# A change to a kernel

A Trainium2 kernel in raw Bass. Each change is traced through the code before it is run; then its result is given, and at the end why.

## The inputs

From the reference program:

~~~python
D_MODEL = 1024
BATCH = 1
SEQ = 512
DEPTH = 4
N_MIXERS = 3
N_A = (DEPTH + 2) // 3
N_B = (DEPTH + 1) // 3
N_C = DEPTH // 3
RMS_EPS = 1e-6
LN_EPS = 1e-5
ROPE_THETA = 10000.0
D_FF = -(-8 * D_MODEL // (3 * 256)) * 256
GM_CHUNK = 128
GM_WIDTH = 2 * D_MODEL
GM_GROUPS = 8
NSA_HEADS = 16
NSA_KV_GROUPS = 4
NSA_HPG = NSA_HEADS // NSA_KV_GROUPS
NSA_HEAD_DIM = D_MODEL // NSA_HEADS
NSA_KV = NSA_KV_GROUPS * NSA_HEAD_DIM
CMP_LEN = 32
CMP_STRIDE = 16
CMP_HIDDEN = 4 * NSA_HEAD_DIM
SEL_LEN = 64
N_SELECT = 8
WIN = 512
NSA_Q_BLOCK = 64
NSA_IN = NSA_HEADS * NSA_HEAD_DIM + 6 * NSA_KV + 3 * NSA_HEADS
RET_HEADS = 4
RET_QK_DIM = D_MODEL // RET_HEADS
RET_V_DIM = 2 * RET_QK_DIM
RET_CHUNK = 128
RET_IN = 2 * RET_HEADS * RET_QK_DIM + 2 * RET_HEADS * RET_V_DIM
kernel_name = "hybrid_gmlp_nsa_retention_trunk"
_drawn_inputs = setup_inputs
def setup_inputs(seed: int = 0) -> dict:
    key = jax.random.key(seed)
    ks = jax.random.split(key, 24)
    f32 = jnp.float32
    def dense(k, shape, fan_in):
        return jax.random.normal(k, shape, f32) * (fan_in ** -0.5)
    def gain(k, shape):
        return 1.0 + 0.05 * jax.random.normal(k, shape, f32)
    x = jax.random.normal(ks[0], (BATCH, SEQ, D_MODEL), f32)
    offs = jax.random.randint(ks[1], (BATCH, 1), 0, 4096, dtype=jnp.int32)
    positions = (offs + jnp.arange(SEQ, dtype=jnp.int32)[None, :]).astype(jnp.int32)
    return {
        "x": x,
        "positions": positions,
        "norm_g": gain(ks[2], (DEPTH, 4, D_MODEL)),
        "ffn_w_gate": dense(ks[3], (DEPTH, D_MODEL, D_FF), D_MODEL),
        "ffn_w_up": dense(ks[4], (DEPTH, D_MODEL, D_FF), D_MODEL),
        "ffn_w_down": dense(ks[5], (DEPTH, D_FF, D_MODEL), D_FF),
        "gm_w_in": dense(ks[6], (N_A, D_MODEL, 2 * GM_WIDTH), D_MODEL),
        "gm_ln_g": gain(ks[7], (N_A, GM_WIDTH)),
        "gm_ln_b": 0.02 * jax.random.normal(ks[8], (N_A, GM_WIDTH), f32),
        "gm_w_s": dense(ks[9], (N_A, GM_GROUPS, GM_CHUNK, GM_CHUNK), GM_CHUNK),
        "gm_b_s": 1.0 + 0.1 * jax.random.normal(ks[10], (N_A, GM_GROUPS, GM_CHUNK), f32),
        "gm_w_out": dense(ks[11], (N_A, GM_WIDTH, D_MODEL), GM_WIDTH),
        "nsa_w_in": dense(ks[12], (N_B, D_MODEL, NSA_IN), D_MODEL),
        "nsa_cmp_pe": 0.1 * jax.random.normal(ks[13], (N_B, 2, CMP_LEN, NSA_HEAD_DIM), f32),
        "nsa_cmp_w1": dense(ks[14], (N_B, 2, CMP_LEN * NSA_HEAD_DIM, CMP_HIDDEN), CMP_LEN * NSA_HEAD_DIM),
        "nsa_cmp_w2": dense(ks[15], (N_B, 2, CMP_HIDDEN, NSA_HEAD_DIM), CMP_HIDDEN),
        "nsa_w_out": dense(ks[16], (N_B, NSA_HEADS * NSA_HEAD_DIM, D_MODEL), NSA_HEADS * NSA_HEAD_DIM),
        "ret_w_in": dense(ks[17], (N_C, D_MODEL, RET_IN), D_MODEL),
        "ret_gn_g": gain(ks[18], (N_C, RET_HEADS * RET_V_DIM)),
        "ret_w_out": dense(ks[19], (N_C, RET_HEADS * RET_V_DIM, D_MODEL), RET_HEADS * RET_V_DIM),
    }
def setup_inputs(seed=0):
    import zlib
    import numpy as np
    out = dict(_drawn_inputs(seed))
    spreads = {}
    factors = {'gm_ln_b': 4.012}
    for name, (base, spread) in spreads.items():
        noise = np.random.default_rng([zlib.crc32(name.encode()), seed]).standard_normal(out[name].shape)
        drawn = base * np.exp(spread * noise) if base else spread * noise
        out[name] = __import__('jax').numpy.asarray(drawn.astype(out[name].dtype))
    for name, factor in factors.items():
        out[name] = (out[name] * factor).astype(out[name].dtype)
    return out
~~~

## The kernel

This version passes the check below. Parts that the changes do not touch are left out, as marked.

~~~python
from contextlib import ExitStack
import numpy as np
import concourse.bass as bass
from concourse import mybir
P = 128
SEQ = 512
D_MODEL = 1024
DT = D_MODEL // P
CH = SEQ // P
D_FF = 2816
FT = D_FF // P
KMAX = 8
# ... lines 13 to 80 left out
def half(hf):
    return slice(HALF * hf, HALF * hf + HALF)
# ... lines 83 to 89 left out
def plan(layers):
# ... lines 91 to 93 left out
    for layer in layers:
        kind = layer % 3
        L = {"layer": layer, "kind": kind, "z": z[kind]}
        z[kind] += 1
        L["b_in"] = b
# ... lines 99 to 114 left out
def build(nc, x, positions, norm_g, ffn_w_gate, ffn_w_up, ffn_w_down,
# ... lines 116 to 120 left out
    with ctx:
# ... lines 122 to 138 left out
        work = place("work", [P, 6, SEQ])
        off_sq = at[0]
        sq = place("sq", [P, 2, SEQ])
        SS = place("SS", [P, SEQ])
        R = place("R", [P, SEQ])
        ones = place("ones", [P, P])
# ... lines 145 to 230 left out
        st = psum("st", 2)
# ... lines 232 to 235 left out
        names = """id_in params params_b cols_done gain_ready ones_ready x_in_a x_in_c x_in_b x_tr h_init
            half_done f_sq7 f_left f_all h_part stat_r
            hi_done lo_done unit_done acc_free f_sq ss_sum stat_f stat_h stat_rd root_done r_ready
            r4_ready r_spread f_scaled h_new a_hi_done h_sq a_lo_done
# ... lines 240 to 251 left out
        (id_in, params, params_b, cols_done, gain_ready, ones_ready, x_in_a, x_in_c, x_in_b, x_tr, h_init,
         half_done, f_sq7, f_left, f_all, h_part, stat_r,
         hi_done, lo_done, unit_done, acc_free, f_sq, ss_sum, stat_f, stat_h, stat_rd, root_done, r_ready,
         r4_ready, r_spread, f_scaled, h_new, a_hi_done, h_sq, a_lo_done,
         silu_done, hid_mul, hid_hi_done, hid_lo_done,
         v_mm, gelu_done, v_stat, v_agg, var_rd, var_root, rstd_ready,
         ws_in, bs_in, ws_masked, ws_tr, ws_t_done, ws_sum_mm, ws_sum_done,
         vn_done, mix_done, bt_done, xb_done, pm_done, g_hi_done, g_lo_done,
         freq_in, pos_in, tab_moved, tab_in, trig_step, trig_ready, sin_done, rope_out, rv_tr, rv_done, rs_done, ro_done,
         o_sum, r_mean_mm, r_mu_ready, ro_cen, ro_sq, ro_csum, r_var_mm, r_var_rd, r_root, r_sd_ready, ry_done, rg_done, y_hi_done, y_lo_done,
         n_tab_in, n_zero, rot_even, rot_odd, rope_t, n_rope, kd_dup, kc_done, kc_half, nv_tr, nv_done, sig_done, gt_done, mask_r,
         stg_ready, cmp_mm, h1_done, kcmp_mm, kcmp_x, kcmp_rot, kcmp_done, vcmp_mm, vblk_done,
         sc_even, sc_odd, sm_done, pexp, pc_done, pc_tr, pc_t, pvc_mm, ocmp_done, dve_step,
         s_mm, max_done, exp_done, t_mm, pt_done, pv_mm, rs_inv, spread_mm, spread_done, o_rd, o_add, o_hi_done, o_lo_done,
         y_tr, y_sb, stored) = [s[n] for n in names]
        def tile(ap, k):
            return ap[k] if isinstance(ap, list) else ap[:, k, :]
        def wide(w, slot):
            return w[:, slot, :, :].rearrange("p (a b) m -> p a (b m)", a=2)
        def into_gmlp(b):
            return b % 2 == 0 and b < N_BOUND and PL[b // 2]["kind"] == 0
        def stage_start(b):
            if b == N_BOUND:
                return N_UNITS, N_OUTS
            L = PL[b // 2]
            return (L["n_in"], L["o_in"]) if b % 2 == 0 else (L["n_up"], L["o_up"])
        def last_tile_units(b):
            return 3 if b % 2 == 0 else {0: 2, 1: 1, 2: 2}[PL[b // 2]["kind"]]
        def rotary_after(b):
            if b % 2 or b == 0 or b == N_BOUND or PL[b // 2]["kind"] == 0:
                return None
            return PL[b // 2]
        def step_of(b, hf, t):
            return 2 * DT * b + DT * hf + t + 1
        def scaled(t):
            return work[:, 4 + t % 4 // 2, half(t % 2)]
# ... lines 288 to 294 stand in the diff
            return 3 * i if c == CH - 1 else (20 + c + i) % BANKS
        def step_bank(s):
            return st[:, :, :] if s % 2 == 0 else acc[:, 1:3, :]
# ... lines 298 to 304 stand in the diff
            def load(n, slot, src, kt):
                wait(sp, lo_done, n - SLOTS + 1)
                sp.dma_start(w_raw[:, slot, 0:kt, :], src.rearrange("(k p) m -> p k m", p=P)).then_inc(loaded[slot], 16)
            def stream(n0, iters, U, src, kts, peel_first=0):
                def step(i):
                    for j in range(U):
                        load(i * U + (n0 + j), (n0 + j) % SLOTS, src(i, j), kts[j % len(kts)])
                loop(sp, iters, step, peel_first)
            def cols(w, r0, r1, c):
                return w[r0:r1, c:c + P] if isinstance(c, int) else w[r0:r1, bass.ds(c, P)]
            sp.dma_start(rows[:, :], norm_g.rearrange("l n (t p) -> (l n t) p", p=P)).then_inc(params, 16)
            def other_rows():
                sp.wait_ge(cols_done, 1)
                sp.dma_start(rows[0:32, :], gm_ln_g.rearrange("z (t p) -> (z t) p", p=P)).then_inc(params_b, 16)
                sp.dma_start(rows[32:64, :], gm_ln_b.rearrange("z (t p) -> (z t) p", p=P)).then_inc(params_b, 16)
                sp.dma_start(rows[64:80, :], ret_gn_g.rearrange("z (t p) -> (z t) p", p=P)).then_inc(params_b, 16)
                sp.dma_start(rows[80:112, :], nsa_cmp_pe[0].rearrange("b (j l) d -> (b j) (l d)", l=2)).then_inc(params_b, 16)
            for L in PL:
                l, z = L["layer"], L["z"]
                first = 1 if L["n_in"] == 0 else 0
                if L["kind"] == 0:
                    for j in range(16):
                        n, grp, kq = L["n_in"] + j, j // 4, j % 4
                        wait(sp, lo_done, n - SLOTS + 1)
                        if n == 2:
                            sp.wait_ge(x_in_a, 16 * CH // 2)
                        sp.dma_start(wide(w_raw, n % SLOTS),
                                     gm_w_in[z, 2 * P * kq:2 * P * (kq + 1), GM_WIDTH + VAL_W * grp:GM_WIDTH + VAL_W * (grp + 1)]
                                     .rearrange("(k p) m -> p k m", p=P)).then_inc(loaded[n % SLOTS], 16)
# ... lines 334 to 340 stand in the diff
                    for j in range(16):
                        load(L["n_in"] + 16 + j, (L["n_in"] + 16 + j) % SLOTS, cols(gm_w_in[z], 0, D_MODEL, j * P), DT)
                    stream(L["n_out"], 2, 8,
                           lambda i, j: cols(gm_w_out[z], (j % 2) * 1024, (j % 2) * 1024 + 1024, i * (4 * P) + (j // 2) * P), TWO)
                if L["kind"] == 1:
                    def partner(u):
                        earlier = [w for w in range(u) if NSA_UNITS[w][1] in ROPED and w % 2 == u % 2]
                        sp.wait_ge(acc_free, L["o_in"] + u + 1)
                        if earlier:
                            sp.wait_ge(n_rope, nth(earlier[-1], ROPED) + 1)
                        for quarter in range(4):
                            to, of = 32 * quarter, 32 * (quarter ^ 1)
                            sp.dma_start(work[to:to + 32, 4 + u % 2, :], work[of:of + 32, u % 2, :]).then_inc([rot_even, rot_odd][u % 2], 16)
                    for u, (c0, _) in enumerate(NSA_UNITS):
                        if u >= 7 and NSA_UNITS[u - 7][1] in ROPED:
                            partner(u - 7)
                        load(L["n_in"] + u, (L["n_in"] + u) % SLOTS, nsa_w_in[z, :, c0:c0 + P], DT)
                        if u in W1_WITH:
                            part = W1_WITH.index(u)
                            rows_of = slice(part % 2 * 1024, part % 2 * 1024 + 1024)
                            sp.dma_start(w1_of[part][:, :, :], nsa_cmp_w1[z, part // 2, rows_of, :]
                                         .rearrange("(j p) n -> p j n", p=P)).then_inc(w1_in[part], 16)
                        if u == ENTRY + 1:
                            sp.wait_ge(a_lo_done, 2 * DT * (L["b_in"] + 1))
                            sp.dma_start(perm[:, :], c_perm).then_inc(n_tab_in, 16)
                            sp.dma_start(causal[:, :], c_causal).then_inc(n_tab_in, 16)
                            sp.dma_start(cmp_bias[:, :, :], c_cmp_bias).then_inc(n_tab_in, 16)
                            sp.dma_start(cmp_keep[:, :, :], c_cmp_keep).then_inc(n_tab_in, 16)
                            for br in range(2):
                                for side in range(2 - br):
                                    sp.dma_start(w2[:, br, :, side * HD:(side + 1) * HD],
                                                 nsa_cmp_w2[z, br].rearrange("(k p) n -> p k n", p=P)).then_inc(n_tab_in, 16)
                    for u in range(len(NSA_UNITS) - 7, len(NSA_UNITS)):
# ... lines 374 to 385 left out
                stream(L["n_down"], 2, 12,
                       lambda i, j: cols(ffn_w_down[l], (j % 3) * 1024, min((j % 3) * 1024 + 1024, D_FF), i * (4 * P) + (j // 3) * P), THREE)
            for c in range(CH):
                sp.wait_ge(y_sb, 2 * (c + 1))
                sp.dma_start(out[0, c * P:(c + 1) * P, :], y_tok[:, c, :]).then_inc(stored, 16)
            sp.wait_ge(stored, 16 * CH)
        @block.tensor
        def _(pe):
            def product(o_bank, lhs_hi, lhs_lo, rhs_hi, rhs_lo, start, stop):
                pe.matmul(o_bank, lhs_hi, rhs_hi, start=start, stop=False)
                pe.matmul(o_bank, lhs_hi, rhs_lo, start=False, stop=False)
                return pe.matmul(o_bank, lhs_lo, rhs_hi, start=False, stop=stop)
            def entry(b):
                n0, o0 = stage_start(b)
                units = [((n0 + j) % SLOTS, (o0 + j) % BANKS) for j in range(ENTRY)]
                wait(pe, acc_free, o0 + ENTRY - BANKS)
                def products(hf, k, of):
                    pe.wait_ge(a_hi_done, step_of(b, hf, k))
                    for j in of:
                        slot, bank = units[j]
                        if hf == 0 and k == 0:
                            pe.wait_ge(lo_done, n0 + j + 1)
                        pe.matmul(acc[:, bank, half(hf)], w_hi[:, slot, k, :], a_hi[:, k, half(hf)], start=k == 0, stop=False)
                        pe.matmul(acc[:, bank, half(hf)], w_lo[:, slot, k, :], a_hi[:, k, half(hf)], start=False, stop=False)
                    pe.wait_ge(a_lo_done, step_of(b, hf, k))
                    for j in of:
                        slot, bank = units[j]
                        last = pe.matmul(acc[:, bank, half(hf)], w_hi[:, slot, k, :], a_lo[:, k, half(hf)], start=False, stop=k == DT - 1)
                        if hf == 1 and k == DT - 1:
                            last.then_inc(unit_done, 1)
                for hf in range(2):
                    for k in range(DT):
                        products(hf, k, range(ENTRY - 1 if hf == 0 and k < 2 else ENTRY))
# ... lines 419 to 426 stand in the diff
                            f_roots(b, 1)
                slot, bank = (n0 + ENTRY) % SLOTS, (o0 + ENTRY) % BANKS
                pe.wait_ge(lo_done, n0 + ENTRY + 1)
                wait(pe, acc_free, o0 + ENTRY - BANKS + 1)
                wait(pe, f_scaled, 2 * DT * b)
# ... lines 432 to 440 stand in the diff
                b, n0, o0 = L["b_in"], L["n_in"], L["o_in"]
                def piece_of(c, k, w, a, start, stop):
                    return pe.matmul(acc[:, (o0 + c) % BANKS, :], a[:, k, c * P:(c + 1) * P], wide(w, (n0 + k // 2) % SLOTS)[:, k % 2, :],
                                     start=start, stop=stop)
                wait(pe, acc_free, o0 - 1)
                for hf in range(2):
                    tiles = (0, 1) if hf == 0 else (2,)
                    for k in range(DT):
                        if hf == 0 and k % 2 == 0:
                            pe.wait_ge(lo_done, n0 + k // 2 + 1)
                        pe.wait_ge(a_hi_done, step_of(b, hf, k))
                        for c in tiles:
                            piece_of(c, k, w_hi, a_hi, k == 0, False)
                            piece_of(c, k, w_lo, a_hi, False, False)
                        pe.wait_ge(a_lo_done, step_of(b, hf, k))
                        for c in tiles:
# ... lines 457 to 466 stand in the diff
                            f_sums(b, 1)
                        if hf == 0 and b and k == 6:
                            f_roots(b, 1)
                if not b:
                    pe.wait_ge(params_b, 64)
                    pe.wait_ge(h_init, 8)
                    pe.transpose(tr[:, 0, 0:112], rows[0:112, :], ident[0:112, 0:112]).then_inc(cols_done, 1)
                wait(pe, acc_free, o0)
                wait(pe, f_scaled, 2 * DT * b)
                for k in range(DT):
                    piece_of(3, k, w_hi, a_hi, k == 0, False)
                    piece_of(3, k, w_lo, a_hi, False, False)
# ... lines 479 to 487 stand in the diff
                for c in range(CH):
                    total = pe.matmul(tr[:, 1, CH + c:CH + c + 1], work[:, 2, c * P:(c + 1) * P], ones[:, 0:1], start=True, stop=True)
                total.then_inc(stat_r, 1)
            def h_spread(b):
                pe.wait_ge(r4_ready, 3 * b + 1)
                if not b:
                    pe.wait_ge(gain_ready, 2)
# ... lines 495 to 504 stand in the diff
                for c in chunks_of(hf):
                    last = pe.matmul(tr[:, 1, c:c + 1], SS[:, c * P:(c + 1) * P], ones[:, 0:1], start=True, stop=True)
                last.then_inc(stat_f, 1)
            def f_rows(b, hf):
                return st[:, 1, half(0)] if hf == 0 else acc[:, (stage_start(b)[1] - 1) % BANKS, half(1)]
            def f_roots(b, hf):
                pe.wait_ge(r4_ready, 3 * b - 1 + hf)
                for i, c in enumerate(chunks_of(hf)):
                    last = pe.transpose(f_rows(b, hf)[:, i * P:(i + 1) * P], r4[:, c:c + 1].broadcast_to([P, P]), ident[:, :])
                last.then_inc(r_spread, 1)
            def tail(b, kts, rhs_hi, rhs_lo):
                n0, o0 = stage_start(b)
                n7, G = n0 - len(kts), len(kts)
                steps = [(t, k) for t in range(G) for k in range(kts[t])]
                for hf in range(2):
                    dst = acc[:, (o0 - 1) % BANKS, half(0)] if hf == 0 else tr[:, 0, half(1)]
                    for kk, (t, k) in enumerate(steps):
                        slot = (n7 + t) % SLOTS
                        if hf == 0 and k == 0:
                            pe.wait_ge(lo_done, n7 + t + 1)
                            if t == 0:
                                wait(pe, acc_free, o0 - BANKS)
                        last = product(dst, w_hi[:, slot, k, :], w_lo[:, slot, k, :], tile(rhs_hi, kk)[:, half(hf)], rhs_lo[:, kk, half(hf)],
                                       kk == 0, kk == len(steps) - 1)
                        if hf == 1:
                            if k == kts[t] - 1:
                                last.then_inc(unit_done, 1)
                            if kk == 4:
                                f_sums(b, 0)
                            if kk == 7:
                                f_roots(b, 0)
                    if hf == 0:
                        last.then_inc(half_done, 1)
# ... lines 538 to 540 left out
            def x_transposes(hf, pair):
                if pair == 0:
                    pe.wait_ge(x_in_b if hf else x_in_a, 16 * CH // 2)
                if pair == 2 and not hf:
                    pe.wait_ge(x_in_c, 16 * CH // 2)
                if hf:
                    pe.wait_ge(h_init, [1, 2, 4, 4][pair])
                for t in range(2):
                    for i, c in enumerate(chunks_of(hf)):
                        last = pe.transpose(x_bank(hf, pair)[:, t * HALF + i * P:t * HALF + (i + 1) * P],
                                            x_tok[:, c, (2 * pair + t) * P:(2 * pair + t + 1) * P], ident[:, :])
# ... lines 552 to 594 left out
            def gmlp(L):
# ... lines 596 to 598 left out
                for grp in range(1, VAL_GROUPS):
                    for kq in range(4):
                        n = n0 + 4 * grp + kq
                        pe.wait_ge(lo_done, n + 1)
                        for c in range(CH):
                            if kq == 0:
                                pe.wait_ge(gelu_done, 2 * M * z + 4 * (grp - 1) + c + 1)
# ... lines 606 to 612 left out
                    if grp == 1:
# ... lines 614 to 617 left out
                    if grp == 2:
                        pe.wait_ge(ws_t_done, z + 1)
                        pe.wait_ge(r_ready, L["b_in"] + 1)
                        for g2 in range(2):
                            last = pe.matmul(st[:, g2, :], ones[:, :], ws_t[:, 4 * g2:4 * g2 + 4, :], start=True, stop=True)
# ... lines 623 to 650 left out
            def attention(L):
                n0, o0 = L["n_in"], L["o_in"]
                last_unit = len(NSA_UNITS) - 1
                def compress(batch):
# ... lines 655 to 659 left out
                    for jj in range(4):
                        j = j0 + jj
                        for hh in range(2):
                            last = pe.matmul(st[:, hh, br * P:br * P + G_NSA * 32].rearrange("p (g n) -> p g n", g=G_NSA)[:, :, 0:N_CMP],
# ... lines 664 to 683 left out
                def cmp_scores(c):
# ... lines 685 to 688 left out
                    for hd in range(H_NSA):
                        at_n = c % 2 * HALF + 32 * (hd // 2)
                        last = pe.matmul(st[:, hd % 2, at_n:at_n + N_CMP], nq[side_of(hd), hd // 2, c * P:(c + 1) * P],
# ... lines 692 to 711 left out
                def turn_values(v):
# ... lines 713 to 718 left out
                    for c in range(CH):
                        last = pe.transpose(tr[:, 0, c * P:(c + 1) * P], work[:, v % 2, c * P:(c + 1) * P], ident[:, :])
                    last.then_inc(nv_tr, 1)
                for u in range(len(NSA_UNITS)):
                    slot, bank = (n0 + u) % SLOTS, (o0 + u) % BANKS
                    if u == 0:
                        entry(L["b_in"])
# ... lines 726 to 734 left out
                    if u == ENTRY:
                        pe.wait_ge(n_tab_in, 16 * 7)
                        pe.wait_ge(r_ready, L["b_in"] + 1)
# ... lines 738 to 820 left out
            def retention(L):
                n0, o0 = L["n_in"], L["o_in"]
                def norm_mean(hd):
                    pe.wait_ge(o_sum, hd * 3)
                    pe.wait_ge(r_ready, L["b_in"] + 1)
                    pe.matmul(st[:, 0, :], ones[:, :], SS[:, :], start=True, stop=True).then_inc(r_mean_mm, 1)
                def norm_var(hd):
                    pe.wait_ge(ro_csum, hd * 3)
                    pe.matmul(st[:, 0, :], ones[:, :], SS[:, :], start=True, stop=True).then_inc(r_var_mm, 1)
                def head(i):
                    later = not (isinstance(i, int) and i == 0)
                    for j in range(12):
                        slot, bank = (n0 + j) % SLOTS, (o0 + j) % BANKS
                        if not later and j <= ENTRY:
                            if j == 0:
                                entry(L["b_in"])
# ... lines 837 to 843 left out
                        if 5 <= j <= 8:
# ... lines 845 to 847 left out
                            for c in range(CH):
                                last = pe.transpose(tr[:, e % 2, c * P:(c + 1) * P], work[:, 4 + e % 2, c * P:(c + 1) * P], ident[:, :])
# ... lines 850 to 897 left out
            pe.transpose(st[:, 1, 0:P], rows[:, :], ident[:, :]).then_inc(cols_done, 1)
# ... lines 899 to 913 left out
            for c in range(CH):
                for d in range(2):
                    k = 2 * c + d
                    pe.wait_ge(h_new, step_of(N_BOUND - 1, c // 2, 4 * d + 3))
# ... lines 918 to 922 left out
        def _(act):
# ... lines 924 to 939 left out
            def residual(b):
# ... lines 941 to 947 left out
                for t in range(DT - 1):
# ... lines 949 to 953 left out
                    act.activation(sq[:, t % 2, :], acc[:, (o0 + t) % BANKS, :], ACT.Square).then_inc(f_sq, 1)
# ... lines 955 to 960 left out
                for dst, table in zip((n_sin, n_cos) if L["kind"] == 1 else (r_sin, r_cos), (t_sin, t_cos)):
                    act.dma_start(dst[:, :], table[:, :]).then_inc(tab_moved, 16)
            def boundary(b):
                n0, o0 = stage_start(b)
                G = last_tile_units(b)
                def last_squares(hf):
                    if hf == 0:
                        act.wait_ge(half_done, b)
                    else:
                        act.wait_ge(unit_done, n0)
                    src = acc[:, (o0 - 1) % BANKS, half(0)] if hf == 0 else tr[:, 0, half(1)]
                    act.activation(work[:, 3, half(hf)], src, ACT.Square).then_inc(f_sq7, 1)
                def root(hf):
                    act.wait_ge(stat_rd, 3 * b - 1 + hf)
                    act.activation(r4[:, 2 * hf:2 * hf + 2], r4[:, 2 * hf:2 * hf + 2], ACT.Sqrt).then_inc(root_done, 1)
                if b:
                    act.activation(r4[:, 7:8], ones[:, 0:1], ACT.Sqrt)
                    split_unit(n0 + AHEAD - G)
                    last_squares(0)
                    root(0)
                    if b == N_BOUND:
                        last_squares(1)
                        root(1)
                        return
                    if G == 3:
                        split_unit(n0 + 1)
                if not b:
                    opening()
                for hf in range(2 if b else 0):
                    for t in range(DT):
                        if hf == 0 and t == 6 and rotary_after(b):
                            act.wait_ge(tab_moved, 32 * (rotary_after(b)["tab"] + 1))
                        act.wait_ge(h_new, step_of(b - 1, hf, t))
# ... lines 994 to 1001 stand in the diff
                            if b and t == 2:
                                last_squares(1)
                                if rotary_after(b):
                                    move_tables(rotary_after(b))
                            if t == 3:
                                split_unit(n0 + AHEAD)
                            if b and t == 5:
# ... lines 1009 to 1015 stand in the diff
                act.activation(r4[:, 0:CH], r4[:, 0:CH], ACT.Sqrt).then_inc(root_done, 1)
                act.wait_ge(r_spread, 3 * b + 1)
                act.activation(R[:, :], st[:, 1, :], ACT.Copy).then_inc(r_ready, 1)
            def opening():
                split_unit(0)
                for hf in range(2):
                    for pair in range(DT // 2):
                        act.wait_ge(h_init, 4 * hf + pair + 1)
                        for t in (2 * pair, 2 * pair + 1):
# ... lines 1025 to 1034 stand in the diff
                kind = NSA_UNITS[v][1]
                i, t = nth(v, ROPED), nth(v, (kind,))
                br = 0 if kind == "ks" else 1
                act.wait_ge(n_rope, i + 1)
                for side in range(2):
                    for to in range(2):
                        last = act.activation(kd[to * HD:(to + 1) * HD, br, 2 * t + side, :], work[side * HD:(side + 1) * HD, 2 + v % 2, :], ACT.Copy)
                last.then_inc(kd_dup, 1)
            act.dma_start(ident[:, :], c_identity).then_inc(id_in, 16)
            for c in range(CH // 2):
                act.dma_start(x_tok[:, c, 0:D_MODEL // 2], x_rows[c][:, 0:D_MODEL // 2]).then_inc(x_in_a, 16)
            for c in range(CH // 2):
                act.dma_start(x_tok[:, c, D_MODEL // 2:D_MODEL], x_rows[c][:, D_MODEL // 2:D_MODEL]).then_inc(x_in_c, 16)
            act.dma_start(freq[:, :], c_freq).then_inc(freq_in, 16)
            act.wait_ge(ones_ready, 1)
            act.activation(r4[:, 7:8], ones[:, 0:1], ACT.Copy)
            act.wait_ge(gain_ready, 1)
            boundary(0)
            for L in PL:
                z, b = L["z"], L["b_in"]
                if L["kind"] == 0:
                    M, n0, o0 = GM_TILES, L["n_in"], L["o_in"]
                    def gelu_v(grp, c):
                        if c < CH - 1:
                            act.wait_ge(v_mm, 12 * z + 3 * grp + c + 1)
                        else:
                            act.wait_ge(unit_done, n0 + 4 * grp + 4)
                        act.activation(gvt[:, c, VAL_W * grp:VAL_W * (grp + 1)], acc[:, (o0 + c) % BANKS, :], ACT.Gelu_apprx_tanh,
                                       scale=r4[:, c:c + 1]).then_inc(gelu_done, 1)
                    act.wait_ge(r4_ready, 3 * b + 1)
                    gelu_v(0, 0)
                    split_unit(n0 + AHEAD + 2)
                    gelu_v(0, 1)
# ... lines 1068 to 1070 left out
                    for grp in range(1, VAL_GROUPS):
                        for kq in range(4):
                            split_unit(n0 + 4 * grp + kq + AHEAD)
                            if grp == 2 and kq == 0:
                                act.wait_ge(ws_tr, z + 1)
                                act.activation(ws_t[:, :, :].rearrange("p (a g) t -> p a (g t)", a=2), tr[:, :, :], ACT.Copy).then_inc(ws_t_done, 1)
                            if grp == 3 and kq == 0:
                                act.wait_ge(ws_sum_mm, z + 1)
                                act.activation(ws_sum[:, :, :].rearrange("p (a g) t -> p a (g t)", a=2), st[:, :, :], ACT.Copy).then_inc(ws_sum_done, 1)
                        for c in range(CH):
                            gelu_v(grp, c)
# ... lines 1082 to 1096 left out
                if L["kind"] == 1:
                    n0, o0 = L["n_in"], L["o_in"]
                    def hidden(br):
# ... lines 1100 to 1102 left out
                        for hh in range(2):
                            src = st[:, hh, br * P:br * P + G_NSA * 32].rearrange("p (g n) -> p g n", g=G_NSA)[:, :, 0:N_CMP]
# ... lines 1105 to 1128 left out
                    for u in range(len(NSA_UNITS) + 1):
# ... lines 1130 to 1148 left out
                        if kind in ("kc", "vc"):
                            t = nth(u, ("kc", "vc"))
                            act.wait_ge(acc_free, o0 + u + 1)
                            for side in range(2):
                                l2 = 1 - side
                                last = act.activation(kc2[l2 * HD:(l2 + 1) * HD, t // 2, 2 * (t % 2) + side, 0:SEQ - l2],
                                                      work[side * HD:(side + 1) * HD, u % 2, l2:SEQ], ACT.Copy)
                            last.then_inc(kc_done, 1)
                        if kind == "gate":
                            act.wait_ge(acc_free, o0 + u + 1)
                            act.activation(work[:, u % 2, :], work[:, u % 2, :], ACT.Sigmoid).then_inc(sig_done, 1)
# ... lines 1160 to 1170 left out
                    def spread_out(g):
                        act.wait_ge(spread_mm, g + 1)
                        wait(act, o_rd, g)
                        act.activation(work[:, 2, :], acc[:, 3, :], ACT.Copy).then_inc(spread_done, 1)
# ... lines 1175 to 1197 left out
                if L["kind"] == 2:
# ... lines 1199 to 1217 left out
                    def squares(hd):
                        for e in range(4):
                            act.wait_ge(ro_cen, (hd - 1) * 4 + (e + 1))
                            act.wait_ge(ro_csum, (hd - 1) * 3 + max(e - 1, 0))
                            act.activation(sq[:, e % 2, :], ro[:, e, :], ACT.Square).then_inc(ro_sq, 1)
# ... lines 1223 to 1234 left out
                    act.activation(r4[:, 7:8], ones[:, 0:1], ACT.Sqrt)
# ... lines 1236 to 1242 left out
                def swiglu(i):
                    for j in range(4):
# ... lines 1245 to 1247 left out
                        if j % 2 == 0:
                            act.wait_ge(acc_free, i * 4 + (L["o_up"] + j + 1))
                            act.activation(work[:, 2 * p, :], work[:, 2 * p, :], ACT.Silu).then_inc(silu_done, 1)
                        else:
                            act.wait_ge(hid_mul, q + 1)
                            act.activation(hid_hi[:, i * 2 + p, :], work[:, 2 * p, :], ACT.Copy).then_inc(hid_hi_done, 1)
# ... lines 1254 to 1260 left out
        def _(dve):
# ... lines 1262 to 1290 left out
            def boundary(b):
# ... lines 1292 to 1294 left out
                def last_tile(hf):
                    dve.wait_ge(f_sq7, 2 * (b - 1) + hf + 1)
                    src = acc[:, bank, half(0)] if hf == 0 else tr[:, 0, half(1)]
                    dve.tensor_copy(F[:, DT - 1, half(hf)], src).then_inc(acc_free if hf == 0 else f_left, 1)
                    dve.wait_ge(ss_sum, DT * b)
                    dve.tensor_tensor(SS[:, half(hf)], SS[:, half(hf)], work[:, 3, half(hf)], ALU.add).then_inc(f_all, 1)
# ... lines 1301 to 1307 left out
                def scale(hf, t):
# ... lines 1309 to 1313 left out
                    rows = st[:, 1, half(0)] if hf == 0 else acc[:, bank, half(1)]
                    if hf or t >= 4:
                        dve.wait_ge(h_new, step_of(b - 1, hf, t) - 4)
                    dve.scalar_tensor_tensor(scaled(t), F[:, t, half(hf)], gain[:, g, t:t + 1], rows, ALU.mult, ALU.mult).then_inc(f_scaled, 1)
                def opening():
                    def pair_in(hf, pair):
                        dve.wait_ge(x_tr, 4 * hf + pair + 1)
                        dve.tensor_copy(h[:, 2 * pair:2 * pair + 2, half(hf)],
                                        x_bank(hf, pair).rearrange("p (t s) -> p t s", t=2)).then_inc(h_init, 1)
                    for pair in range(DT // 2):
                        pair_in(0, pair)
                        split_unit(pair)
                        low(0, 0, 2 * pair)
                        low(0, 0, 2 * pair + 1)
                    pair_in(1, 0)
                    for pair in range(DT // 2):
                        if pair + 1 < DT // 2:
                            pair_in(1, pair + 1)
                        low(0, 1, 2 * pair)
                        low(0, 1, 2 * pair + 1)
# ... lines 1334 to 1376 left out
            def low(b, hf, t):
                g = 4 * PL[b // 2]["layer"] + 2 * (b % 2)
                dve.wait_ge(a_hi_done, step_of(b, hf, t))
                dve.scalar_tensor_tensor(a_lo[:, t, half(hf)], h[:, t, half(hf)], gain[:, g, t:t + 1], a_hi[:, t, half(hf)].bitcast(f32),
# ... lines 1381 to 1404 left out
            def attention(L):
# ... lines 1406 to 1438 left out
                def cmp_softmax(c):
                    rows32 = ex[:, c % 2, :].rearrange("p (h n) -> p h n", h=H_NSA)[:, :, 0:N_CMP]
                    split32 = ex[:, c % 2, :].rearrange("p (hp x n) -> p x hp n", x=2, n=32)[:, :, :, 0:N_CMP]
                    scores = st[:, :, c % 2 * HALF:c % 2 * HALF + HALF].rearrange("p x (hp n) -> p x hp n", n=32)[:, :, :, 0:N_CMP]
# ... lines 1443 to 1460 left out
                for u in range(len(NSA_UNITS) + 1):
                    if u < len(NSA_UNITS):
# ... lines 1463 to 1481 left out
                        dst, src = work[:, u % 2, :], acc[:, (o0 + u) % BANKS, :]
# ... lines 1483 to 1489 left out
                    if v >= 0 and NSA_UNITS[v][1] in ROPED:
# ... lines 1491 to 1497 left out
                        dve.tensor_tensor(work[:, 2 + v % 2, :], work[:, v % 2, :], n_cos[:, :], ALU.mult)
                        dve.tensor_tensor(work[:, 4 + v % 2, :], work[:, 4 + v % 2, :], n_sin[:, :], ALU.mult).then_inc(rope_t, 1)
                cmp_softmax(CH - 1)
                n, last_part = len(STEPS), len(PARTS) - 1
                for s in range(n + 2):
# ... lines 1503 to 1527 left out
                    if v >= 0 and STEPS[v][2] == last_part:
# ... lines 1529 to 1532 left out
                        dve.tensor_tensor(work[:, g % 2, :], acc[:, 0, :], work[:, 2, :], ALU.mult).then_inc(o_rd, 1)
            dve.memset(ones[:, :], 1.0).then_inc(ones_ready, 1)
            dve.wait_ge(cols_done, 1)
            dve.tensor_copy(gain[:, :, :], st[:, 1, 0:P]).then_inc(gain_ready, 1)
            dve.wait_ge(gain_ready, 1)
            boundary(0)
            for L in PL:
                z, b = L["z"], L["b_in"]
                if L["kind"] == 0:
                    n0, o0, M = L["n_in"], L["o_in"], GM_TILES
                    def stats(grp, c):
                        dve.wait_ge(gelu_done, 2 * M * z + 4 * grp + c + 1)
                        dve.bn_stats(vstat[:, c, grp, :], gvt[:, c, VAL_W * grp:VAL_W * (grp + 1)]).then_inc(v_stat, 1)
                    for grp in range(VAL_GROUPS):
                        for kq in range(4):
                            if grp or kq >= 2:
                                split_unit(n0 + 4 * grp + kq + AHEAD)
                        for c in range(CH):
                            stats(grp, c)
# ... lines 1552 to 1559 left out
                    def gate_in(m):
                        dve.scalar_tensor_tensor(work[:, m % 2, 0:P], ws_sum[:, m // 2, :], lnp[:, 32 + M * z + m:33 + M * z + m],
# ... lines 1562 to 1565 left out
                        dve.scalar_tensor_tensor(work[:, 2 + m % 3, :].rearrange("p (c t) -> p c t", c=CH),
                                                 tr[:, m % 2, :].rearrange("p (c t) -> p c t", c=CH), lnp[:, M * z + m:M * z + m + 1],
                                                 work[:, m % 2, 0:P].unsqueeze(1).broadcast_to([P, CH, P]),
                                                 ALU.mult, ALU.add).then_inc(xb_done, 1)
                    for j in range(M):
                        split_unit(n0 + 16 + j + AHEAD)
                        if j == 0:
                            dve.wait_ge(var_root, z + 1)
                            dve.reciprocal(vsd[:, :], vsd[:, :]).then_inc(rstd_ready, 1)
                            dve.wait_ge(r_ready, L["b_in"] + 1)
# ... lines 1576 to 1597 left out
                if L["kind"] == 2:
# ... lines 1599 to 1603 left out
                    def rotate(i, j, k):
# ... lines 1605 to 1607 left out
                        dve.tensor_tensor(work[:, 0, :], A, r_cos[:, :], ALU.mult)
                        dve.tensor_tensor(work[:, 1, :], A, r_sin[:, :], ALU.mult).then_inc(acc_free, 1)
                        dve.tensor_tensor(work[:, 2, :], Bk, r_sin[:, :], ALU.mult)
                        dve.tensor_tensor(work[:, 3, :], Bk, r_cos[:, :], ALU.mult).then_inc(acc_free, 1)
                    def centre(hd):
                        dve.wait_ge(r_mean_mm, hd)
                        dve.tensor_scalar(r_mu[:, :], st[:, 0, :], 1.0 / R_V, None, ALU.mult).then_inc(r_mu_ready, 1)
# ... lines 1615 to 1617 left out
                    def variance(hd):
                        dve.wait_ge(r_var_mm, hd)
                        dve.tensor_scalar(r_sd[:, :], st[:, 0, :], 1.0 / R_V, LN_EPS, ALU.mult, ALU.add).then_inc(r_var_rd, 1)
# ... lines 1621 to 1633 left out
                    def head(i):
                        later = not (isinstance(i, int) and i == 0)
                        for j in range(12):
# ... lines 1637 to 1642 left out
                            elif 4 <= j < 8:
# ... lines 1644 to 1646 left out
                                dve.tensor_tensor(work[:, 4 + e % 2, :], acc[:, (o0 + j) % BANKS, :], R[:, :], ALU.mult).then_inc(acc_free, 1)
# ... lines 1648 to 1682 left out
                def swiglu(i):
                    for j in range(4):
# ... lines 1685 to 1688 left out
                        leave(i * 4 + (L["n_up"] + j), work[:, j, :], (L["o_up"] + j) % BANKS, R[:, :])
# ... lines 1690 to 1693 left out
        def _(pool):
            def residual_sum(b):
                wait(pool, stat_f, 2 * (b - 1))
                pool.memset(SS[:, :], 0.0).then_inc(ss_sum, 1)
                for t in range(DT - 1):
                    pool.wait_ge(f_sq, (DT - 1) * (b - 1) + t + 1)
                    pool.wait_ge(ss_sum, DT * (b - 1) + t + 1)
                    pool.tensor_tensor(SS[:, :], SS[:, :], sq[:, t % 2, :], ALU.add).then_inc(ss_sum, 1)
            def joins(b):
                for hf in range(2):
                    for t in range(DT):
                        pool.wait_ge(f_scaled, step_of(b - 1, hf, t))
                        pool.tensor_tensor(h[:, t, half(hf)], h[:, t, half(hf)], scaled(t), ALU.add).then_inc(h_new, 1)
# ... lines 1707 to 1709 left out
            for L in PL:
                z, b = L["z"], L["b_in"]
                if L["kind"] == 0:
# ... lines 1713 to 1716 left out
                    for m in range(M):
                        pool.wait_ge(gelu_done, 2 * M * z + M + m + 1)
                        pool.wait_ge(xb_done, M * z + m + 1)
                        pool.tensor_tensor(gu[:, m, :], work[:, 2 + m % 3, :], gu[:, m, :], ALU.mult).then_inc(pm_done, 1)
                if L["kind"] == 1:
# ... lines 1722 to 1724 left out
                    for u, (_, kind) in enumerate(NSA_UNITS):
                        if kind in ("kc", "vc"):
# ... lines 1727 to 1729 left out
                            for side in range(2):
                                wait(pool, kc_half, 2 * t + side)
                                pool.tensor_copy(kc2[side * HD:(side + 1) * HD, t // 2, 2 * (t % 2) + side, 0:SEQ - side],
                                                 work[side * HD:(side + 1) * HD, u % 2, side:SEQ]).then_inc(kc_half, 1)
# ... lines 1734 to 1742 left out
                        t1, t2 = work[:, 2 + u % 2, :], work[:, 4 + u % 2, :]
# ... lines 1744 to 1747 left out
                    for g in range(H_NSA):
# ... lines 1749 to 1753 left out
                        pool.tensor_tensor(o_sum_t[:, hp, :], o_sum_t[:, hp, :], work[:, g % 2, :], ALU.add).then_inc(o_add, 1)
# ... lines 1755 to 1757 left out
                if L["kind"] == 2:
                    o0 = L["o_in"]
                    def head(i):
                        later = not (isinstance(i, int) and i == 0)
                        for k in range(2):
# ... lines 1763 to 1766 left out
                            pool.tensor_tensor(dst[:, 0, :], work[:, 0, :], work[:, 2, :], ALU.subtract)
                            pool.tensor_tensor(dst[:, 1, :], work[:, 3, :], work[:, 1, :], ALU.add).then_inc(rope_out, 1)
# ... lines 1769 to 1779 left out
                    def square_sum(hd):
                        pool.wait_ge(r_mu_ready, hd)
                        for e in range(1, 4):
# ... lines 1783 to 1785 left out
                            pool.tensor_tensor(SS[:, :], sq[:, 0, :] if e == 1 else SS[:, :], sq[:, e % 2, :], ALU.add).then_inc(ro_csum, 1)
# ... lines 1787 to 1791 left out
                def swiglu(i):
                    for p in range(2):
# ... lines 1794 to 1796 left out
                        pool.tensor_tensor(work[:, 2 * p, :], work[:, 2 * p, :], work[:, 2 * p + 1, :], ALU.mult).then_inc(hid_mul, 1)
                        pool.wait_ge(hid_hi_done, q + 1)
                        pool.tensor_tensor(hid_lo[:, i * 2 + p, :], work[:, 2 * p, :], hid_hi[:, i * 2 + p, :].bitcast(f32),
# ... lines 1800 to 1834 left out
~~~

## The check

Each version is built for the chip and then run in the instruction-level simulator with its race detector on. The run must end, and the outputs must be finite and agree with the reference within bounds. A version can fail by a data race, a semaphore race, a deadlock, NaN or inf, wrong values, a read of memory that it has not written, or a refusal by the build. The simulator fills memory that was never written with NaN and refuses most reads of bytes that still belong to an earlier tile.

## Change 1, to the kernel above

~~~diff
--- before.py
+++ after.py
@@ -288,7 +288,7 @@
         def x_bank(hf, pair):
             return [tr[:, 0, :], tr[:, 1, :], acc[:, 3 if hf else 2, :], st[:, 1, :] if hf else acc[:, 3, :]][pair]
         def squares_of(t):
-            return sq[:, t // 2, half(t % 2)] if t < 4 else work[:, t // 2 - 2, half(t % 2)]
+            return sq[:, t % 4, :] if t % 4 < 2 else work[:, t % 4 - 2, :]
         def side_of(hd):
             return slice(HD * (hd % 2), HD * (hd % 2) + HD)
         def cmp_bank(c, i):
@@ -298,7 +298,6 @@
         OUT_BEGUN = [L["n_out"] for L in PL if L["kind"] == 2]
         x_rows = [x[0, c * P:(c + 1) * P, :] for c in range(CH)]
         OPEN_X = {(0, 0): (0, 2), (0, 1): (0, 3), (0, 3): (1, 0), (0, 4): (1, 1), (0, 5): (1, 2), (0, 6): (1, 3)}
-        OPEN_SQUARES = {(0, 5): (0, 0), (1, 1): (0, 1), (1, 5): (1, 0), (1, 7): (1, 1)}
         block = ctx.enter_context(nc.Block())
         @block.sync
         def _(sp):
@@ -334,7 +333,7 @@
                         if n == AHEAD:
                             other_rows()
                         if j == 7:
-                            sp.wait_ge(stat_h, 4 * L["b_in"] + 4)
+                            sp.wait_ge(stat_h, 2 * L["b_in"] + 2)
                             sp.dma_start(ws_raw[:, :, :], gm_w_s[z].rearrange("g t s -> t g s")).then_inc(ws_in, 16)
                             sp.wait_ge(a_lo_done, 2 * DT * (L["b_in"] + 1))
                             sp.dma_start(bs[:, :, :], gm_b_s[z].partition_broadcast(P)).then_inc(bs_in, 16)
@@ -419,8 +418,8 @@
                         if hf == 0 and k == 1:
                             products(0, 0, [ENTRY - 1])
                             products(0, 1, [ENTRY - 1])
-                        if k % 4 == 3:
-                            square_sums(b, hf, k // 4)
+                        if hf == 1 and k == 5:
+                            square_sums(b, 0)
                         if hf == 0 and b and k == 3:
                             f_sums(b, 1)
                         if hf == 0 and b and k == 6:
@@ -432,9 +431,11 @@
                 for k in range(DT):
                     last = product(acc[:, bank, :], w_hi[:, slot, k, :], w_lo[:, slot, k, :], a_hi[:, k, :], a_lo[:, k, :],
                                    k == 0, k == DT - 1)
-                    if k == 1:
+                    if k == 0:
+                        square_sums(b, 1)
+                    if k == 2:
                         h_total(b)
-                    if k == 4:
+                    if k == 5:
                         h_spread(b)
                 last.then_inc(unit_done, 1)
             def value_entry(L):
@@ -457,10 +458,8 @@
                             last = piece_of(c, k, w_hi, a_lo, False, k == DT - 1)
                             if k == DT - 1:
                                 last.then_inc(v_mm, 1)
-                        if b and k % 4 == 3:
-                            square_sums(b, hf, k // 4)
-                        if not b and (hf, k) in OPEN_SQUARES:
-                            square_sums(0, *OPEN_SQUARES[hf, k])
+                        if hf == 1 and k == 5:
+                            square_sums(b, 0)
                         if not b and (hf, k) in OPEN_X:
                             x_transposes(*OPEN_X[hf, k])
                         if hf == 0 and b and k == 3:
@@ -479,9 +478,11 @@
                     last = piece_of(3, k, w_hi, a_lo, False, k == DT - 1)
                     if k % 2 == 1:
                         last.then_inc(unit_done, 1)
-                    if k == 1:
+                    if k == 0:
+                        square_sums(b, 1)
+                    if k == 2:
                         h_total(b)
-                    if k == 4:
+                    if k == 5:
                         h_spread(b)
             def h_total(b):
                 pe.wait_ge(h_part, b + 1)
@@ -495,10 +496,10 @@
                 for c in range(CH):
                     spread = pe.transpose(st[:, 1, c * P:(c + 1) * P], r4[:, c:c + 1].broadcast_to([P, P]), ident[:, :])
                 spread.then_inc(r_spread, 1)
-            def square_sums(b, hf, grp):
-                pe.wait_ge(h_sq, step_of(b, hf, 4 * grp + 3))
+            def square_sums(b, grp):
+                pe.wait_ge(h_sq, DT * b + 4 * grp + 4)
                 for j in range(4):
-                    last = pe.matmul(st[32 * j:32 * j + 32, 0, half(hf)], ones[:, 0:32], squares_of(4 * grp + j), start=grp == 0, stop=grp == 1)
+                    last = pe.matmul(st[32 * j:32 * j + 32, 0, :], ones[:, 0:32], squares_of(j), start=grp == 0, stop=grp == 1)
                 last.then_inc(stat_h, 1)
             def f_sums(b, hf):
                 pe.wait_ge(f_all, 2 * (b - 1) + hf + 1)
@@ -994,8 +995,9 @@
                         act.activation(a_hi[:, t, half(hf)], h[:, t, half(hf)], ACT.Copy,
                                        scale=gain[:, gain_of(b), t:t + 1]).then_inc(a_hi_done, 1)
                         if hf:
-                            act.wait_ge(stat_h, 4 * b + t // 4 + 1)
-                        act.activation(squares_of(t), h[:, t, half(hf)], ACT.Square).then_inc(h_sq, 1)
+                            if t == 4:
+                                act.wait_ge(stat_h, 2 * b + 1)
+                            act.activation(squares_of(t), h[:, t, :], ACT.Square).then_inc(h_sq, 1)
                         if hf == 0:
                             if b and t == 1 and G >= 2:
                                 split_unit(n0 + 2)
@@ -1009,7 +1011,7 @@
                                 root(1)
                 if not b:
                     act.activation(r4[:, 7:8], ones[:, 0:1], ACT.Sqrt)
-                act.wait_ge(stat_h, 4 * b + 4)
+                act.wait_ge(stat_h, 2 * b + 2)
                 act.activation(work[:, 2, :], st[:, 0, :], ACT.Copy).then_inc(h_part, 1)
                 split_unit(n0 + AHEAD + 1)
                 act.wait_ge(stat_rd, 3 * b + 1)
@@ -1025,10 +1027,10 @@
                             act.activation(a_hi[:, t, half(hf)], h[:, t, half(hf)], ACT.Copy, scale=gain[:, gain_of(0), t:t + 1]).then_inc(a_hi_done, 1)
                         if hf == 0 and pair < AHEAD:
                             split_unit(pair + 1)
-                        for t in (2 * pair, 2 * pair + 1):
-                            if hf:
-                                act.wait_ge(stat_h, t // 4 + 1)
-                            act.activation(squares_of(t), h[:, t, half(hf)], ACT.Square).then_inc(h_sq, 1)
+                        for t in (2 * pair, 2 * pair + 1) if hf else ():
+                            if t == 4:
+                                act.wait_ge(stat_h, 1)
+                            act.activation(squares_of(t), h[:, t, :], ACT.Square).then_inc(h_sq, 1)
             def gain_of(b):
                 return 4 * PL[b // 2]["layer"] + 2 * (b % 2)
             def duplicate(v):
~~~

### Trace

**Step 1. The diff, in order.**
- `squares_of(t)`: full-width tiles; `sq[:, t % 4, :]` for t % 4 in 0, 1, and `work[:, t % 4 - 2, :]` (slots 0, 1) for 2, 3.
- `OPEN_SQUARES` is removed.
- SP, j == 7: wait on `stat_h` goes from `4*b_in+4` to `2*b_in+2`, ahead of the `ws_raw` load.
- `entry`, loop body: `square_sums(b, hf, k // 4)` at every k % 4 == 3 becomes `square_sums(b, 0)` at hf == 1, k == 5.
- `entry`, last unit: `square_sums(b, 1)` at k == 0, `h_total` at k == 2, `h_spread` at k == 5.
- `value_entry`, loop body and last chunk: the same placement.
- `square_sums(b, grp)`: waits `h_sq >= 8b + 4*grp + 4`; four matmuls into `st[32j:32j+32, 0, :]`, 512 columns; one `stat_h` increment.
- ACT `boundary`: squares only in hf == 1, full width, with a `stat_h >= 2b+1` wait at t == 4; the later wait becomes `2b+2`.
- ACT `opening`: squares only in hf == 1, with `stat_h >= 1` at t == 4.

**Step 2. Names and counts.** `OPEN_SQUARES` had its only printed use in `value_entry`, and that use is gone. `h_sq` now rises by 8 per boundary. `square_sums(b, 0)` needs 8b+4 and `square_sums(b, 1)` needs 8b+8, which matches. `stat_h` rises by 2 per boundary: 2b+1 after grp 0 and 2b+2 after grp 1. The SP and ACT constants agree. Any use of `h_sq` or `stat_h` in lines left out cannot be checked.

**Step 3. PSUM shape and flags.** Each matmul writes 32 partitions by 512 fp32, exactly one 2 KiB bank. The four outputs lie in four quadrants. The Trainium skill's PSUM page gives the zero region as the bank times the written quadrants, so the `start` of j = 1 leaves the bits of j = 0 alone. Group 0 starts each quadrant and group 1 accumulates. Between them no printed line touches bank `st[:, 0]`; of `st`, `x_bank` and `f_rows` use only `st[:, 1]`. The old form opened the hf 0 and hf 1 groups one after the other; the new one opens one group per quadrant. The arithmetic closes.

**Step 4. Boundary 0, ACT side.** In `opening`, hf = 1, pair 0 does a_hi for t 0, 1 and then squares 0, 1. Pair 1 does a_hi 2, 3 and squares 2, 3, so `h_sq` = 4. Pair 2 does a_hi for t 4 and 5 first (`a_hi_done` = 14) and only then waits `stat_h >= 1` before square 4. Is the full-width h present? `h_init >= 4*hf + pair + 1`, at least 5 in hf 1, covers the four hf 0 pair copies and the current hf 1 pair. It does.

**Step 5. Boundary 0, PE side.** Layer 0 is kind 0, so `value_entry`. At hf 1, k 5 it waits `a_hi_done >= step_of(0,1,5)` = 8+5+1 = 14. ACT has supplied 14 before its own wait. The `a_lo_done` wait needs DVE `low(0,1,5)`. That needs the same a_hi and h from `pair_in(1,2)`; `pair_in(1,3)`, issued before it, needs `x_tr` 8 from `x_transposes(1,3)` at (0, 6), earlier on PE. PE then reaches `square_sums(0, 0)`, needs `h_sq` 4, has it, and posts `stat_h` = 1. ACT proceeds with squares 4 to 7. Square 4 overwrites sq slot 0 only after the matmul that reads it. The opening gets through because a_hi is issued in pairs ahead of the squares.

**Step 6. Last chunk of boundary 0.** After k == 0, `square_sums(0, 1)` waits `h_sq` 8. ACT needs a_hi 6, 7 and the squares, none of which depends on later PE work. Then `stat_h` = 2, ACT copies `st[:, 0, :]` to `work[:, 2, :]` and increments `h_part`, and PE's `h_total` at k == 2 waits for that. No cycle shows. SP at j == 7 waits `stat_h` 2, whereas the PE work up to there uses weight units 0 to 3, loaded earlier.

**Step 7. Boundary 1, ACT side.** Here the loop is not paired. For each t it does, in this order: wait `h_new`, activation into `a_hi` with `a_hi_done`, then with hf = 1 the wait at t == 4, then the square. Values with b = 1:
- start: `a_hi_done` = 16, `h_sq` = 8, `stat_h` = 2.
- hf 0, t 0..7: `a_hi_done` = 24, no squares.
- hf 1, t 0..3: `a_hi_done` = 28, `h_sq` = 12.
- hf 1, t 4: a_hi gives 29, then `act.wait_ge(stat_h, 2 * b + 1)` = 3.

Nothing further on ACT, the a_hi of t = 5 included, is issued until `stat_h` reaches 3.

**Step 8. Can PE post that third `stat_h`?** The only printed increment is in `square_sums`. For b = 1, `entry` calls `square_sums(1, 0)` at hf == 1, k == 5, after `products(hf, k, range(...))` in the same trip. `products(1, 5, ...)` opens with `pe.wait_ge(a_hi_done, step_of(b, hf, k))` = 16 + 8 + 5 + 1 = 30. The count stands at 29. PE's preceding trip k = 4 needed 29 and passes, so PE stops at k = 5.

**Step 9. Could something else close the gap?** The 30th `a_hi_done` would come from ACT's t = 5 activation, which sits behind the blocked wait in ACT's in-order stream. The only other printed line that increments it, in ACT's `opening`, ran in boundary 0; DVE's `low` only waits on it. PE waits for 30, ACT waits for `stat_h` 3, and each is produced after the other's wait. This is a cycle on every schedule. The earlier placement had PE call its hf 0 sums at k = 3 and k = 7 of hf 0, so the ACT wait at hf 1 was always served by work needing no later a_hi.

**Step 10. The other entry path.** `value_entry` with b > 0 (layer 3, b = 6) also calls `square_sums(b, 0)` after the k == 5 `a_hi_done` wait in hf 1, so it has the same cycle. Boundary 1 is met first.

**Step 11. Hazards before that point.** In boundary 1, squares 0 to 3 write `sq` 0, 1 and `work` 0, 1. Pool's reads of `sq` in `residual_sum` precede the `f_scaled`/`h_new` chain that ACT waits on. `scaled` uses `work` 4, 5 and `last_squares` uses slot 3, both disjoint. h full width is covered by `h_new` for both halves. No printed race comes earlier.

**Step 12. Weighing.** The cycle at boundary 1 between ACT's t == 4 wait and PE's k == 5 placement is certain given the printed lines. Boundary 0 escapes only through its paired order. The forecast is that the run stops in the first FFN entry with PE waiting on `a_hi_done` 30 and ACT on `stat_h` 3.

Verdict before the run: it deadlocks (chance of passing: 2 in 100).

### Result

The version deadlocked.

~~~text
DeadlockException: Deadlock detected!
simulate(): machine quiescent with 55 timeline(s) still parked — deadlock:
  core 0 I-12652: parked on SemWait { wait: SyncWait { sync_type: semaphore, id: 132, ant_name: Some("stat_h"), wait_mode: sem_ge_imm, wait_value: Some(3), wait_reg: None }, receive_overhead_ns: 8 }
  core 0 I-15267: parked on SemWait { wait: SyncWait { sync_type: semaphore, id: 140, ant_name: Some("a_hi_done"), wait_mode: sem_ge_imm, wait_value: Some(30), wait_reg: None }, receive_overhead_ns: 7 }
[cut]
~~~

## Trying a fix

Steps 7 to 9 of the trace found this cycle: `stat_h` 3 is ACT's wait at t == 4 of boundary 1, and `a_hi_done` 30 belongs to PE's hf 1, k == 5. The message is cut. Calling group 0 at k == 4, in `value_entry` too (step 10), needs only 29.

~~~diff
--- before.py
+++ after.py
@@ -419,5 +419,5 @@
                             products(0, 0, [ENTRY - 1])
                             products(0, 1, [ENTRY - 1])
-                        if hf == 1 and k == 5:
+                        if hf == 1 and k == 4:
                             square_sums(b, 0)
                         if hf == 0 and b and k == 3:
@@ -459,5 +459,5 @@
                             if k == DT - 1:
                                 last.then_inc(v_mm, 1)
-                        if hf == 1 and k == 5:
+                        if hf == 1 and k == 4:
                             square_sums(b, 0)
                         if not b and (hf, k) in OPEN_X:
~~~

ACT issues the t = 4 `a_hi` before its wait and the first four squares before that, so PE at k == 4 has 29 and `h_sq` 12. Both counts per boundary stay. The risks are left-out DVE lines that might delay `low(b, 1, 4)`, and `square_sums(b, 1)` now standing behind the last unit's `lo_done` wait, which ACT's split at t == 3 likely serves. A race on `work` slots 0 and 1 could also have been hidden; waits on `r_ready` likely exclude it. Chance of passing: 86 in 100.

The patched version passed the check.

The run confirms that the calls at `k == 4` end the deadlock and that no second fault shows in the simulator; the patched version was not run on a chip. The patch cures the fault and gives up no part of the change: `h_sq` 12 precedes `a_hi_done` 29 on ACT. The `value_entry` hunk was not tested alone. The remarks on DVE, the split and `r_ready` were guesses at left-out lines. ACT's `t == 4` wait could instead follow the activation of t = 5, if the square of t = 4, which overwrites `sq` slot 0, moves behind it too (not run).

## Why change 1 failed

The rule comes from the code and the message: an increment must not sit behind a wait that only later instructions of its own waiter can satisfy. Before the change, ACT's wait at `t == 4` of `hf` 1 was served in boundary 1 by sums that PE called in `hf` 0, and in boundary 0, through `OPEN_SQUARES`, by sums at `hf` 1, k == 1. Both calls come ahead of any PE wait for an activation later than t = 4 of `hf` 1.

A chip would hang too (not run): the Trainium skill's page "Debugging Trainium Hangs" lists an unsatisfiable set of semaphore waits as a usual cause.

The trace in hindsight. The forecast was right, by the real cause. Steps 7 and 8 decided it, and step 9 closed the ways out with ACT's program order and the lack of another printed increment in boundary 1. Step 5's account of boundary 0 holds: the paired loop posts 14 before ACT waits. Step 10's cycle at b = 6 was not reached by the failing run. Step 2 left open unseen uses of `h_sq` and `stat_h`, and step 11's clearance covers printed lines only; the patched version keeps both counts and the full-width squares, and the check found no fault in them.

To carry over. When a reduction is moved later in one engine's loop, compare the highest count that engine has already waited for at the new place with the count the other engine has posted when it waits for the reduction. Do this at each boundary whose issue order differs, since the paired first one here hid the cycle of the unpaired ones.
